# A change to a kernel

A Trainium2 kernel in raw Bass. Each change is traced through the code before it is run; then its result is given, and at the end why.

## The inputs

From the reference program:

~~~python
D_MODEL = 1024
BATCH = 1
SEQ = 256
DEPTH = 2
N_MIXERS = 2
N_HEADS = 16
HEAD_DIM = D_MODEL // N_HEADS
MOBA_BLOCK = 256
MOBA_TOPK = 3
Q_CHUNK = 32
ROPE_THETA = 10000.0
CONV_WIDTH = 3
D_FF = 2816
RMS_EPS = 1e-6
NEG_INF = -1e30
N_CONV_LAYERS = (DEPTH + 1) // 2
N_ATTN_LAYERS = DEPTH // 2
POOL_WINDOWS = (2, 4, 8, 16)
POOL_GROUP = D_MODEL // 8
POOL_WIDTH = POOL_GROUP * len(POOL_WINDOWS)
SSM_D_INNER = D_MODEL
SSM_HEAD_DIM = 64
SSM_HEADS = SSM_D_INNER // SSM_HEAD_DIM
SSM_GROUPS = 2
SSM_STATE = 128
SSM_CONV = 4
SSM_CHUNK = 128
SSM_CONV_DIM = SSM_D_INNER + 2 * SSM_GROUPS * SSM_STATE
EVEN_IN = POOL_WIDTH + SSM_D_INNER + SSM_CONV_DIM + SSM_HEADS
EVEN_MIX = POOL_WIDTH + SSM_D_INNER
FOX_HEADS = 8
FOX_HEAD_DIM = 64
FOX_WIDTH = FOX_HEADS * FOX_HEAD_DIM
MLA_HEADS = 8
MLA_NOPE = 64
MLA_ROPE = 32
MLA_V = 64
MLA_Q_RANK = 512
MLA_KV_RANK = 256
ODD_IN = 3 * FOX_WIDTH + FOX_HEADS + MLA_Q_RANK + MLA_KV_RANK + MLA_ROPE
ATTN_BLOCK = 128
LN_EPS = 1e-5
def setup_inputs(seed=0):
    out = dict(first_inputs(seed))
    for name, value in second_inputs(seed + 1).items():
        if name != "x":
            out[name + "_2"] = value
    return out
def setup_inputs(seed=0):
    import zlib
    import numpy as np
    out = dict(_drawn_inputs(seed))
    spreads = {}
    factors = {'ffn_norm': 3.149,
     'pool_scale_2': 3.271,
     'conv_b_2': 8.0,
     'q_norm_w_2': 8.0,
     'kv_norm_w_2': 8.0,
     'fgate_b_2': 36.136}
    for name, (base, spread) in spreads.items():
        noise = np.random.default_rng([zlib.crc32(name.encode()), seed]).standard_normal(out[name].shape)
        drawn = base * np.exp(spread * noise) if base else spread * noise
        out[name] = __import__('jax').numpy.asarray(drawn.astype(out[name].dtype))
    for name, factor in factors.items():
        out[name] = (out[name] * factor).astype(out[name].dtype)
    return out
~~~

## The kernel

This version passes the check below. Parts that the changes do not touch are left out, as marked.

~~~python
import itertools
from contextlib import ExitStack
import numpy as np
import concourse.bass as bass
from concourse import mybir
F32 = mybir.dt.float32
F32R = mybir.dt.float32r
ACT = mybir.ActivationFunctionType
ALU = mybir.AluOpType
AX_X = mybir.AxisListType.X
D, S, FF = 1024, 256, 2816
CW = 2048
NRAW, NHI, NLO = 4, 5, 4
# ... lines 14 to 16 left out
    def f(stage, name, layer, c0, n=256, pad=None):
# ... lines 18 to 36 left out
    for half in range(2):
        for part in range(3):
# ... lines 39 to 64 left out
PLAN = weight_plan()
CHUNKS = {}
for _i, _p in enumerate(PLAN):
    CHUNKS.setdefault(_p[0], []).append(_i)
PER = {stage: PLAN[c[0]][6] for stage, c in CHUNKS.items()}
KTS = {stage: len(c) * PER[stage] for stage, c in CHUNKS.items()}
HEADED = ("ffn0", "ffn1", "ffn2", "ffn3")
LAST = {stage: 3 if stage == "down3" else 2 for stage in PER}
WIDE = HEADED + ("sc",)
# ... lines 74 to 100 left out
    for name, half in (("rope", 32), ("rope2", 16)):
# ... lines 102 to 113 left out
ALPHA = float((2 * 2) ** 0.25)
# ... lines 115 to 155 left out
    steps, stage = [], None
# ... lines 157 to 180 left out
def end_steps(stage, b):
    kts = range(KTS[stage] - LAST[stage] * PER[stage], KTS[stage])
# ... lines 183 to 187 left out
    for n, kt in enumerate(kts):
# ... lines 189 to 200 left out
def head_steps(h, b):
    stage = f"head_{h}" if h in HEADED else h
    lo = [("lo", stage, kt, 0) for kt in range(8)]
# ... lines 204 to 220 left out
def ffn_steps(q, b):
    out = head_steps(f"ffn{q}", b - 1)
    for n in range(2, 22):
        out += [("f", f"ffn{q}", n, 0)] + [("headturn", f"ffn{q}", 1)] * (n == 2) + [("f", f"ffn{q}", n, 1)]
        done = (0, 1, 2) if n == 2 else (n,)
# ... lines 226 to 235 left out
    for kt in range(22 - 2 * LAST[f"down{q}"]):
# ... lines 237 to 252 left out
    for kt in range(4):
# ... lines 254 to 263 left out
STEPS = all_steps()
# ... lines 265 to 268 left out
        _, stage, kt, t = s
# ... lines 270 to 273 left out
        _, stage, t, j, kt = s
        return kt == KTS[stage] - 1 or ((t, j) == (1, 1) and kt % PER[stage] == PER[stage] - 1)
    return False
T_AT = {s: n + 1 for n, s in enumerate(x for x in STEPS if releases(x))}
# ... lines 278 to 293 left out
class Seq:
    def __init__(self, eng, sem):
        self.eng, self.sem, self.n, self.past = eng, sem, 0, {}
    def wait_ge(self, sem, value):
        if self.past.get(sem.name, 0) < value:
            self.past[sem.name] = value
            self.eng.wait_ge(sem, value)
    def own(self, instruction):
        instruction.then_inc(self.sem, 1)
        self.n += 1
# ... lines 304 to 319 left out
def program(nc, ctx, wts, vec, cst, rows, small, pw, x_in, out):
    sem = lambda name: ctx.enter_context(nc.semaphore(name))
# ... lines 322 to 325 left out
    wraw = fixed.take([128, NRAW, CW])
    wh = fixed.take([128, NHI, CW], F32R)
    wl = fixed.take([128, NLO, CW], F32R)
    X = fixed.take([128, 2, D])
    XN = fixed.take([128, 2, D])
# ... lines 331 to 340 left out
    st = fixed.take([128, 64])
    mhalf = fixed.take([128, 2])
    mix_base = (fixed.at + ALIGN - 1) // ALIGN * ALIGN
    ps = ctx.enter_context(nc.psum_tensor("ps", [128, 8, 512], F32))
# ... lines 345 to 354 left out
    def half_of(j):
        return slice(j * 512, (j + 1) * 512)
    def tok(t):
        return slice(t * 128, (t + 1) * 128)
# ... lines 359 to 377 left out
    zS = XN
# ... lines 379 to 410 left out
    lf = area.take([128, 16])
    f_soft = [area.take([128, 16]) for _ in range(5)]
    turned_at = area_at(xt_at)
    qmT, kmT = turned_at.take([96, 8, S]), turned_at.take([96, 8, S])
    Mo_h, Mo_l = odd_q.take([128, 4, S], F32R), odd_q.take([128, 4, S], F32R)
    Oh, Ol = area_at(grow_at).take([128, 4, S], F32R), area_at(brow_at).take([128, 4, S], F32R)
    cqkv = [[XN[:, t, 0:512] for t in range(2)], [XN[:, t, 512:768] for t in range(2)]]
    qm = [XN[:, t, 0:768] for t in range(2)]
    odd_tmp = [XN[:, 0, 768 + 128 * i:896 + 128 * i].rearrange("p (h d) -> p h d", d=16) for i in range(2)]
    krt, kr2 = (XN[:, 1, 768 + 64 * i:832 + 64 * i].rearrange("p (t d) -> p t d", d=32) for i in range(2))
    s_rawread = sem("s_first_half_read")
    s_x = [sem("s_x0_loaded"), sem("s_x1_loaded")]
    s_id, s_in, s_row = sem("s_identity_loaded"), sem("s_constants_loaded"), sem("s_rows_loaded")
    s_vec, s_full = sem("s_vectors_loaded"), sem("s_first_x_copied")
    s_first = [sem(f"s_first_weights{n}_loaded") for n in range(2)]
    s_zeros = sem("s_zeros_made")
    s_raw = [sem(f"s_weights{i}_loaded") for i in range(NRAW)]
    s_hi, s_lo = sem("s_weights_hi"), sem("s_weights_lo")
    s_f, s_t = sem("s_f_chunk_done"), sem("s_t_chunk_done")
    s_half = sem("s_half_made")
    s_add, s_sq, s_stats, s_pow = sem("s_residual"), sem("s_squared"), sem("s_stats"), sem("s_rsqrt")
    s_diag, s_rrm, s_rr = sem("s_first_rsqrt_spread"), sem("s_first_rsqrt_rows"), sem("s_first_scale_made")
    s_cs, s_ones = sem("s_sc_c_scaled"), sem("s_ones_made")
    s_norm, s_turn, s_xh, s_xl = sem("s_normed"), sem("s_turned"), sem("s_x_hi"), sem("s_x_lo")
    s_out = sem("s_stored")
    s_sc_c, s_sc_v, s_sc_tap = sem("s_sc_c"), sem("s_sc_cv"), sem("s_sc_tap")
    s_sc_p, s_sc_h, s_sc_l = sem("s_sc_product"), sem("s_sc_hi"), sem("s_sc_lo")
    s_sc_half, s_sc_wide = sem("s_sc_low_half_copied"), sem("s_sc_wide_summed")
    s_tap, s_cv, s_silu = sem("s_ffn_tap"), sem("s_ffn_conv"), sem("s_ffn_silu")
    s_wide, s_half_out = sem("s_ffn_wide_summed"), sem("s_ffn_wide_half_copied")
# ... lines 441 to 474 left out
    def split_at(i):
        return i + 1
    def used(i):
        stage, form = PLAN[i][0], PLAN[i][1]
        c = CHUNKS[stage].index(i)
        if form == "F":
            return s_f, F_AT[stage, c + (2 if stage[:3] == "ffn" else 1 if stage == "even" else 0)]
        kt = (c + 1) * PER[stage] - 1
        if stage in ENDED and kt >= KTS[stage] - LAST[stage] * PER[stage]:
            return s_t, T_AT["part", stage, 1, 1, kt]
        return s_t, T_AT["t", stage, kt, 1]
# ... lines 486 to 545 left out
    def t_bank(stage, t, j):
        if stage in ("z1", "z2"):
            return 3 * t if stage == "z1" else 1 + t
        return T_BANK[stage] + t if stage in T_BANK else 2 * t + j
# ... lines 550 to 552 left out
        if stage in T_BANK or stage in ("z1", "z2"):
# ... lines 554 to 563 left out
        if stage in ("q0", "k0"):
# ... lines 565 to 585 left out
        kt = (valued_from(16 * a + last) - 16 * a) // 2
# ... lines 587 to 591 left out
        kt = kt if a == 0 else kt % 4
# ... lines 593 to 596 left out
    def t_in(stage, kt, lo):
        if stage == "sc_out":
            return (Ml if lo else Mh)[:, kt, :]
        if stage[:4] == "down":
            return (HTl if lo else HTh)[:, kt, :]
        if stage in ("moba_out", "odd_out"):
            return head_out(int(stage == "odd_out"), kt, lo)
        if stage == "even_out":
            return ((Pl if lo else Ph)[:, kt, :]) if kt < 4 else (XTl if lo else XTh)[:, kt - 4, :]
        if stage == "uq":
            return (CQl if lo else CQh)[:, kt, :]
        if stage == "ukv":
            return (CKl if lo else CKh)[:, kt, :]
        return (XTl if lo else XTh)[:, kt, :]
    def t_ready(stage, kt):
        if stage == "sc_out":
            return s_sc_l, kt // 2 + 1
        if stage[:4] == "down":
            return s_hl, 11 * int(stage[4]) + kt // 2 + 1
        if stage in ("moba_out", "odd_out"):
            return s_ol, valued_at(16 * (stage == "odd_out") + 2 * kt + 1)
        if stage == "even_out":
            return (s_pl, kt + 1) if kt < 4 else (s_yt, (kt - 4) // 2 + 1)
        if stage in ("uq", "ukv"):
            return s_lat, 3 if stage == "ukv" else kt // 2 + 1
        return x_ready(t_norm(stage), kt)
# ... lines 623 to 670 left out
    def qk_of(a, h, is_q, cols):
        if a == 0:
            return (qT if is_q else kT)[64 * (h % 2):64 * (h % 2) + 64, h // 2, cols]
        if h < 8:
            return (qh if is_q else kh)[:, h, cols]
        return (qmT if is_q else kmT)[:, h - 8, cols]
    def att_scale(a, h):
        return float(96) ** -0.5 if a == 1 and h >= 8 else 0.125
    def acc(t, j):
        return ps[:, 2 * t + j, :]
    def turned(t, j):
        return ps[:, 4 + 2 * t + j, :].rearrange("p (k s) -> p k s", k=4)
    def xt_of(x, t, j):
        return x[:, 4 * j:4 * j + 4, tok(t)]
# ... lines 685 to 690 left out
    def rows_of(t, j):
        return X[:, t, half_of(j)]
    def pe_program():
        mm, turn = nc.tensor.matmul, nc.tensor.transpose
        def f_block(stage, n, blk):
            i = f_chunk(stage, n)
            width, bank, b = PLAN[i][5], f_bank(stage, n), f_ready(stage)
            H = wh[:, i % NHI, 0:8 * width].rearrange("p (k n) -> p k n", k=8)
            L = wl[:, i % NLO, 0:8 * width].rearrange("p (k n) -> p k n", k=8)
            o, c = ps[:, bank, blk * S:(blk + 1) * S], slice(blk * 128, (blk + 1) * 128)
            if blk == 0:
                pe.wait_ge(*((s_hi, split_at(i)) if stage in WIDE else (s_lo, split_at(i))))
                pe.wait_ge(*f_bank_free(stage, n))
            if stage in WIDE:
                order = (4, 5, 6, 7, 0, 1, 2, 3) if (stage, n) == ("sc", 1) else range(8)
                last = order[7]
                blocks = (blk,) if stage in HEADED and n == 2 else (0, 1) if blk == 0 else ()
                cols = [slice(0, 128), slice(128, 256)]
                for m in blocks:
                    for kt in order[:7]:
                        pe.wait_ge(*x_ready(b, kt))
                        mm(ps[:, bank + m, :], H[:, kt, cols[m]], XT[:, kt, :, :].rearrange("p c s -> p (c s)"),
                           start=kt == order[0], stop=False)
                pe.wait_ge(s_lo, split_at(i))
                pe.wait_ge(*x_ready(b, last))
                for m in blocks:
                    for kt in order:
                        mm(ps[:, bank + m, 0:S], L[:, kt, cols[m]], XTh[:, kt, :], start=False, stop=False)
                for m in blocks:
                    ins = mm(ps[:, bank + m, :], H[:, last, cols[m]], XT[:, last, :, :].rearrange("p c s -> p (c s)"),
                             start=False, stop=True)
                if blocks and blocks[-1] == 1:
                    ins.then_inc(s_f, 1)
                return
            for k0 in (0, 4):
                if k0 == 4:
                    pe.wait_ge(s_lo, split_at(i))
                for kt in range(k0, k0 + 4):
                    pe.wait_ge(s_xh, xh_at(b, 1, kt // 4))
                    mm(o, H[:, kt, c], XTh[:, kt, :], start=kt == 0, stop=False)
                    mm(o, L[:, kt, c], XTh[:, kt, :], start=False, stop=False)
                for kt in range(k0, k0 + 4):
                    pe.wait_ge(*x_ready(b, kt))
                    ins = mm(o, H[:, kt, c], XTl[:, kt, :], start=False, stop=kt == 7)
            if blk == width // 128 - 1:
                ins.then_inc(s_f, 1)
        def first_half(quarter):
            W = wraw[:, 0, 0:CW // 2].rearrange("p (k n) -> p k n", k=4)
            pe.wait_ge(*f_bank_free("sc", 0))
            pe.wait_ge(s_first[quarter], 16)
            for blk in range(2):
                for kt in (2 * quarter, 2 * quarter + 1):
                    ins = mm(ps[:, blk, 0:S], W[:, kt, blk * 128:(blk + 1) * 128], XF[:, kt, :], start=kt == 0, stop=False)
            ins.then_inc(s_rawread, 1)
        def second_half():
            H = wh[:, 0, :].rearrange("p (k n) -> p k n", k=8)
            L = wl[:, 0, :].rearrange("p (k n) -> p k n", k=8)
            for w, x in ((H, XTh), (H, XTl), (L, XTh)):
                pe.wait_ge(*((s_hi, 1) if w is H else (s_lo, 1)))
                pe.wait_ge(*((s_xh, xh_at(0, 1, 1)) if x is XTh else (s_xl, xl_at(0, 1, 1))))
                for blk in range(2):
                    for kt in range(4, 8):
                        ins = mm(ps[:, blk, 0:S], w[:, kt, blk * 128:(blk + 1) * 128], x[:, kt, :], start=False,
                                 stop=w is L and kt == 7)
            ins.then_inc(s_f, 1)
        def t_part(step, stage, kt, t, js, passes=(0, 1, 2)):
            per = PER[stage]
            i, k, cols = CHUNKS[stage][kt // per], kt % per, t_cols(stage)
            n = PLAN[i][5]
            H = wh[:, i % NHI, 0:n * per].rearrange("p (k n) -> p k n", k=per)
            L = wl[:, i % NLO, 0:n * per].rearrange("p (k n) -> p k n", k=per)
            hi, lo = t_in(stage, kt, False)[:, tok(t)], t_in(stage, kt, True)[:, tok(t)]
            pe.wait_ge(s_lo, split_at(i))
            one_tile = stage[:4] == "head" or stage in ("q0", "z0", "cq")
            if one_tile:
                pe.wait_ge(s_xh, xh_at(t_norm(stage), t, kt // 4))
            else:
                pe.wait_ge(*t_ready(stage, kt))
            for part in passes:
                a, w = ((hi, H), (hi, L), (lo, H))[part]
                if one_tile and part == 2:
                    pe.wait_ge(s_xl, xl_at(t_norm(stage), t, kt // 4))
                for j in js:
                    if kt == 0 and part == 0:
                        pe.wait_ge(*t_bank_free(stage, t, j))
                    c0, c1 = cols[j]
                    ins = mm(ps[:, t_bank(stage, t, j), 0:c1 - c0], a, w[:, k, c0:c1],
                             start=kt == 0 and part == 0, stop=kt == KTS[stage] - 1 and part == 2)
            if releases(step):
                ins.then_inc(s_t, 1)
        def turn_rows(b, t, j):
            bank, src = 4 + 2 * t + j, (X if b >= 4 or b == 0 else XN)[:, t, half_of(j)]
            if b > 0:
                pe.wait_ge(*turn_bank_free(b, bank))
                pe.wait_ge(s_norm, normed_at(b, t, j))
            else:
                pe.wait_ge(s_id, 16)
                pe.wait_ge(s_x[t], 16)
            for i in range(4):
                ins = turn(ps[:, bank, tok(i)], src[:, tok(i)], ident)
            ins.then_inc(s_turn, 1)
        def head_turned(stage, t):
            pe.wait_ge(*head_copied(stage, t))
            for i in range(4):
                if i % 2 == 0:
                    pe.wait_ge(*acc_free(f_ready(stage), 1, i // 2))
                ins = turn(head_bank(t, i), head_rows(t)[:, tok(i)], ident)
            ins.then_inc(s_headt, 1)
        def scores(a, h):
# ... lines 800 to 811 left out
            for t, c0, c1 in ((0, 0, 128), (1, 128, 384)):
                for i in heads:
                    ins = mm(ps[:, 4 + i % 2, c0:c1], qk_of(a, i, True, tok(t)), qk_of(a, i, False, slice(0, c1 - c0)),
# ... lines 815 to 817 left out
        def turn_probs(s, a, h):
# ... lines 819 to 821 left out
            for c in range(3):
                ins = turn(ps[:, 6, tok(c)], Pb[:, h % 4, tok(c)], ident)
            ins.then_inc(s_pt, 1)
        def values(a, last):
            PT, first = ATT_MEM[a][1], valued_from(16 * a + last) - 16 * a
# ... lines 827 to 830 left out
            if a == 0:
                pe.wait_ge(s_vc, 2 * (last // 8) + 2)
            else:
                pe.wait_ge(*((s_vf, 2) if last < 8 else (s_kva, 2)))
            pe.wait_ge(s_ptc, 16 * a + last + 1)
            for n, h in enumerate(range(first, last, 2)):
                for kt, q, p in ((0, slice(0, 256), slice(0, 256)), (1, slice(128, 256), slice(256, 384))):
                    for i in (h, h + 1):
                        ins = mm(ps[64 * (i % 2):64 * (i % 2) + 64, 7, n * S + q.start:n * S + q.stop],
                                 value_of(a, i, kt), PT[:, i % 4, p], start=kt == 0, stop=kt == 1)
            ins.then_inc(s_pv, 1)
        def cross(s, half, is_q, i0):
            pe.wait_ge(*six_free(s))
            pe.wait_ge(s_rope, max(ROPE_AT["rope", half, is_q, t] for t in range(2)))
            for i in range(2):
                for t in range(2):
                    c0 = 512 * (1 - is_q) + (2 * i0 + i) * 128
                    ins = turn(ps[:, 6, i * S + t * 128:i * S + (t + 1) * 128], XN[:, t, c0:c0 + 128], ident)
            ins.then_inc(s_cross, 1)
        def even_step(name, *k):
# ... lines 851 to 853 left out
            if name == "mix":
# ... lines 855 to 857 left out
                mm(ps[:, bank, 0:S], pwt[:, g, :], summed(2 * (g % 2) + (g + 1) % 2), start=True,
                   stop=True).then_inc(s_mix, 1)
            elif name == "ends":
                pe.wait_ge(s_dready, 1)
                mm(ps[:, bank, 0:16], GT, da[:, 0:16], start=True, stop=True)
                mm(ps[:, bank, 16:32], U, da[:, 16:32], start=True, stop=True).then_inc(s_endm, 1)
# ... lines 864 to 880 left out
            elif name == "decay":
                n = k[0]
                pe.wait_ge(s_after, 1)
                for part, spread in enumerate((s_spread, s_spread_lo)):
                    pe.wait_ge(spread, n + 1)
                    ins = mm(ps[:, bank, :], GTr[:], uda[:, part].rearrange("p i l -> p (i l)"),
                             start=part == 0, stop=part == 1)
                ins.then_inc(s_decm, 1)
            elif name == "state":
# ... lines 890 to 892 left out
                mm(ps[:, bank, :], Btok[:, tok(g)], xdec[:, half_of(g)], start=True, stop=True).then_inc(s_stm, 1)
            elif name == "ysum":
# ... lines 895 to 898 left out
                for i in range(4):
                    h = 8 * g + 4 * q + i
                    ins = mm(ps[:, bank, i * 64:(i + 1) * 64], ex[:, n % 2, i, :], xdt[:, c, h * 64:(h + 1) * 64],
                             start=True, stop=True)
                ins.then_inc(s_ym, 1)
            elif name == "yoff":
# ... lines 905 to 907 left out
                mm(ps[:, bank, 0:256], xb[:, 10 + g, 128:256], prev[:, h0 * 64:(h0 + 4) * 64], start=True,
                   stop=True).then_inc(s_yom, 1)
            elif name == "yt":
                pe.wait_ge(s_gn, 2)
                for i in range(2):
                    for t in range(2):
                        ins = turn(ps[:, bank, i * S + t * 128:i * S + (t + 1) * 128],
                                   xtok[:, t, tok(2 * k[0] + i)], ident)
                ins.then_inc(s_ytm, 1)
        def latent(k):
# ... lines 918 to 920 left out
            for i in range(2):
                for t in range(2):
                    ins = turn(ps[:, bank, i * S + t * 128:i * S + (t + 1) * 128],
                               cqkv[k // 2][t][:, tok(2 * (k % 2) + i)], ident)
            ins.then_inc(s_latm, 1)
        def forget_sums():
            pe.wait_ge(s_lf, 1)
            pe.wait_ge(s_xl, xl_at(6, 1, 0))
            mm(ps[0:8, 6, 0:S], lf[:, 0:8], UO, start=True, stop=False)
            mm(ps[0:8, 6, 128:S], lf[:, 8:16], U, start=False, stop=True).then_inc(s_fcm, 1)
# ... lines 931 to 944 left out
        for s in STEPS:
            kind, k = s[0], s[1:]
            if kind == "f":
                if k[:2] == ("sc", 0):
                    second_half()
                else:
                    f_block(*k)
            elif kind == "t":
                t_part(s, *k, js=range(len(t_cols(k[0]))))
            elif kind == "hi":
                t_part(s, *k, js=[0], passes=(0, 1))
            elif kind == "lo":
                t_part(s, *k, js=[0], passes=(2,))
            elif kind == "headturn":
                head_turned(*k)
            elif kind == "part":
                t_part(s, k[0], k[3], k[1], [k[2]])
            elif kind == "turn":
                turn_rows(*k)
            elif kind == "turn0":
                turn_rows(0, *k)
            elif kind == "first":
                first_half(*k)
            elif kind == "scale":
                t = k[0]
                pe.wait_ge(s_full, 4)
                pe.wait_ge(s_diag, t + 1)
                turn(ps[:, 7, tok(t)], diag[:, t, :], ident).then_inc(s_rrm, 1)
            elif kind == "warmup":
                pe.wait_ge(s_zeros, 1)
                for _ in range(k[0]):
                    mm(ps[:, 0, 0:256], Mh[:, 0, 0:128], Mh[:, 0, :], start=True, stop=True)
# ... lines 977 to 992 left out
    def act_program():
        copy, activation = nc.scalar.copy, nc.scalar.activation
        nxt = [NHI]
        def hi(i):
            if i >= len(PLAN):
                return
            w, r, k = PLAN[i][5] * PLAN[i][6], i % NRAW, i % NHI
            act.wait_ge(s_raw[r], 16 * (i // NRAW + 1))
            if i >= NHI:
                act.wait_ge(*used(i - NHI))
            copy(wh[:, k, 0:w], wraw[:, r, 0:w]).then_inc(s_hi, 1)
        def first_hi():
            sl = slice(CW // 2, CW)
            act.wait_ge(s_raw[0], 16)
            copy(wh[:, 0, sl], wraw[:, 0, sl]).then_inc(s_hi, 1)
        def squared(b, t, j):
            act.wait_ge(s_add, 4 * (b - 1) + 2 * t + j + 1)
            activation(acc(t, j), rows_of(t, j), ACT.Square,
                       accum_out=st[:, 4 * t + j:4 * t + j + 1]).then_inc(s_sq, 1)
        def first_tap(dst, src, name, col, done, bias=None):
            for blk in range(2):
                sl = slice(blk * S, (blk + 1) * S)
                if bias is None:
                    activation(dst[:, sl], src[:, sl], ACT.Copy, scale=vcol(name, col + blk)).then_inc(done, 1)
                else:
                    activation(dst[:, sl], src[:, sl], ACT.Identity, scale=vcol(name, col + blk),
                               bias=vcol(bias[0], bias[1] + blk)).then_inc(done, 1)
# ... lines 1020 to 1026 left out
        def low_half(q, n):
# ... lines 1028 to 1031 left out
            copy(conv_in(q, n).rearrange("p (a s) -> p a s", a=2), ps[:, bank:bank + 2, S:2 * S]).then_inc(s_half_out, 1)
        def sc_low_half(n, dst):
            bank = f_bank("sc", n)
            act.wait_ge(s_f, F_AT["sc", n])
            copy(dst[:, n // 3 % 2, :].rearrange("p (a s) -> p a s", a=2), ps[:, bank:bank + 2, S:2 * S]).then_inc(s_sc_half, 1)
# ... lines 1037 to 1048 left out
        def product_hi(q, m):
            act.wait_ge(s_pr, 11 * q + m + 1)
            copy(pair(HTh, m), yu[:, m % 2, :]).then_inc(s_hh, 1)
        def exps(a, h):
            H, (Pb, _, sc), k = 16 * a + h, ATT_MEM[a], h % 4
            act.wait_ge(s_nmax, H + 1)
            activation(Pb[:, k, 0:128], Pb[:, k, 0:128], ACT.Exp, bias=sc[:, k, 0:1], scale=-1.0,
                       accum_out=sc[:, k, 4:5])
            activation(Pb[:, k, 128:384], Pb[:, k, 128:384], ACT.Exp, bias=sc[:, k, 1:2], scale=-1.0,
                       accum_out=sc[:, k, 5:6]).then_inc(s_exp, 1)
        def copy_probs(a, h):
# ... lines 1060 to 1062 left out
            copy(ATT_MEM[a][1][:, h % 4, :], ps[:, 6, 0:384]).then_inc(s_ptc, 1)
        def heads_hi(a, last):
            act.wait_ge(s_pv, valued_at(16 * a + last))
            copy(heads_out(a, last, False), heads_sum(a, last)).then_inc(s_oh, 1)
        def copy_cross(s, half, is_q, i0):
            s3 = ps[:, 6, :].rearrange("p (a b) -> p a b", a=2)
            i1 = 4 * half + 2 * i0
            act.wait_ge(s_cross, CROSS_AT[s])
            if is_q:
                copy(qT[:, i1:i1 + 2, :], s3).then_inc(s_crossed, 1)
            else:
                copy(kT[:, i1:i1 + 2, :], s3).then_inc(s_crossed, 1)
        def copy_values(stage, v, c0, done):
            act.wait_ge(s_t, t_end(stage))
            for t in range(2):
                copy(v[:, t, c0:c0 + 512], ps[:, t_bank(stage, t, 0), :]).then_inc(done, 1)
# ... lines 1079 to 1083 left out
        def scaled_hi(dst, src, kts, name, done):
            for n, kt in enumerate(kts):
                ins = activation(dst(kt), src[:, n * S:(n + 1) * S], ACT.Copy, scale=vcol(name, kt))
            ins.then_inc(done, 1)
        def even_step(name, *k):
# ... lines 1089 to 1111 left out
            elif name == "ends":
                act.wait_ge(s_dready, 1)
                copy(GTr[:], GT).then_inc(s_after, 1)
# ... lines 1115 to 1128 left out
            elif name == "btok":
                act.wait_ge(s_btm, 1)
                copy(Btok[:], ps[:, bank, 0:256]).then_inc(s_bt, 1)
            elif name == "xtok":
                g, t = k
                act.wait_ge(s_xtm, 2 * g + t + 1)
                copy(xtok[:, t, half_of(g)], ps[:, bank, :]).then_inc(s_xtok, 1)
# ... lines 1136 to 1148 left out
            elif name == "state":
                act.wait_ge(s_stm, k[0] + 1)
                copy(prev[:, half_of(k[0])], ps[:, bank, :]).then_inc(s_prev, 1)
            elif name == "zsilu":
                half, t = k
                c0, n = ((0, 496), (496, 264), (760, 264))[half]
                act.wait_ge(s_t, T_AT["lo", "z0", 7, 0] if half == t == 0 else t_end(f"z{half}"))
                if half == 0:
                    act.wait_ge(s_dtadd, t + 1)
                activation(zS[:, t, c0:c0 + n], ps[:, t_bank(f"z{half}", t, 0), 0:n], ACT.Silu).then_inc(s_zs, 1)
            elif name == "gate":
                for t in range(2):
                    act.wait_ge(s_gate, t + 1)
                    activation(xdt[:, t, :], xtok[:, t, :], ACT.Square, accum_out=st[:, t:t + 1]).then_inc(s_gsq, 1)
# ... lines 1163 to 1165 left out
        def odd_step(name, *k):
            if name == "lsq":
                x, t = k
                n, c = (512, 256)[x], 40 + 2 * x + t
                act.wait_ge(s_t, T_AT["lo", "cq", 7, 0] if (x, t) == (0, 0) else t_end(("cq", "ckv")[x]))
                if x:
                    act.wait_ge(s_fin, 2)
                activation(cqkv[x][t], ps[:, 2 - 2 * x + t, 0:n], ACT.Square,
                           accum_out=st[:, c:c + 1]).then_inc(s_lsq, 1)
# ... lines 1175 to 1182 left out
            elif name == "queries":
                t = k[0]
                act.wait_ge(s_latm, 3)
                act.wait_ge(s_t, T_AT["t", "uq", 3, t])
                copy(qm[t].rearrange("p (a h d) -> p a h d", a=2, d=96)[:, :, :, 0:64],
                     ps[:, 2 * t:2 * t + 2, 0:384].rearrange("p a (h d) -> p a h d", d=96)[:, :, :, 0:64]
                     ).then_inc(s_qa, 1)
            elif name == "kvs":
# ... lines 1191 to 1193 left out
                act.wait_ge(s_t, T_AT["t", "ukv", 1, t])
                b2 = ps[:, 2 * t:2 * t + 2, :]
                k3 = km[:, t, :].rearrange("p (h d) -> p h d", d=96)
                copy(k3[:, :, 0:64], b2.rearrange("p a (h c d) -> p (a h) c d", c=2, d=64)[:, :, 0, :]
                     ).then_inc(s_ka, 1)
                copy(vm[:, t, :].rearrange("p (h d) -> p h d", d=64),
                     b2.rearrange("p a (h c d) -> p (a h) c d", c=2, d=64)[:, :, 1, :]).then_inc(s_kva, 1)
            elif name == "across":
                a, i = k
                act.wait_ge(s_acm, ACROSS_AT["across", a, i])
                copy((kmT if a else qmT)[:, 2 * i:2 * i + 2, :].rearrange("p a b -> p (a b)"),
                     ps[0:96, 6, :]).then_inc(s_ac, 1)
            elif name in ("qcopy", "kcopy"):
# ... lines 1207 to 1210 left out
                d4 = (kh if is_k else qh)[0:64, 4 * m:4 * m + 4, :].rearrange("p (a c) s -> p a c s", c=2)
                copy(d4[:, :, 0, :], s3[0:64])
                copy(d4[:, :, 1, :], s3[64:128]).then_inc(s_kc if is_k else s_qc, 1)
            elif name == "vfcopy":
                copy_values("vf", vf, 0, s_vf)
        for s in STEPS:
            kind, k = s[0], s[1:]
            if kind in ("pump", "pump_hi"):
                hi(nxt[0])
                nxt[0] += 1
            elif kind == "whi":
                if k[0] == 0:
                    first_hi()
                else:
                    hi(k[0])
            elif kind == "square":
                t = k[0]
                act.wait_ge(s_x[t], 16)
                for j in range(2):
                    activation((cv if t else cS)[:, j, :], X[:, t, half_of(j)], ACT.Square,
                               accum_out=st[:, 4 * t + j:4 * t + j + 1]).then_inc(s_sq, 1)
            elif kind == "warmup":
                if k[0] == WARM_START:
                    first = slice(CST["ident"], NCST)
# ... lines 1235 to 1239 left out
            elif kind == "add":
                if k[0] < 5:
                    squared(*k)
            elif kind == "diag":
# ... lines 1244 to 1246 left out
                activation(diag[:, t, :], ones[:], ACT.Copy, scale=st[:, 60 + t:61 + t]).then_inc(s_diag, 1)
            elif kind == "turned0":
                t, j = k
                act.wait_ge(s_full, 2 * j + t + 1)
                copy(xt_of(XTh, t, j), XF[:, 4 * j:4 * j + 4, tok(t)]).then_inc(s_xh, 1)
            elif kind == "turn":
                b, t, j = k
                act.wait_ge(s_turn, xh_at(b, t, j))
                copy(xt_of(XTh, t, j), turned(t, j)).then_inc(s_xh, 1)
            elif kind == "evict":
                stage, t = k
                act.wait_ge(s_t, T_AT[("lo", f"head_{stage}", 7, 0) if t == 0 else ("t", f"head_{stage}", 7, 1)])
                act.wait_ge(s_turn, xh_at(f_ready(stage), 0, t))
                copy(head_rows(t), ps[:, t, :]).then_inc(s_headc, 1)
# ... lines 1261 to 1277 left out
            elif kind == "sc_b":
# ... lines 1279 to 1283 left out
                copy(pair(Mh, m), prod[:, m % 2, :]).then_inc(s_sc_h, 1)
# ... lines 1285 to 1307 left out
    def dve_program():
        tt, ts, stt = nc.vector.tensor_tensor, nc.vector.tensor_scalar, nc.vector.scalar_tensor_tensor
        nxt = [NLO]
        def lo(i):
            if i >= len(PLAN):
                return
            w, r, h, k = PLAN[i][5] * PLAN[i][6], i % NRAW, i % NHI, i % NLO
            if i >= NLO:
                dve.wait_ge(*used(i - NLO))
            dve.wait_ge(s_hi, split_at(i))
            tt(wl[:, k, 0:w], wraw[:, r, 0:w], wh[:, h, 0:w].bitcast(F32), ALU.subtract).then_inc(s_lo, 1)
        def first_lo():
            sl = slice(CW // 2, CW)
            dve.wait_ge(s_hi, 1)
            tt(wl[:, 0, sl], wraw[:, 0, sl], wh[:, 0, sl].bitcast(F32), ALU.subtract).then_inc(s_lo, 1)
        def sc_wide_sum(n, dst):
            d = dst[:, n // 3 % 2, :].rearrange("p (a s) -> p a s", a=2)
            bank = f_bank("sc", n)
            dve.wait_ge(s_sc_half, n)
            tt(d, ps[:, bank:bank + 2, 0:S], d, ALU.add).then_inc(s_sc_wide, 1)
        def added(b, t, j):
            xs, c = rows_of(t, j), st[:, 4 * t + j:4 * t + j + 1]
            stage = END_STAGE[b]
            dve.wait_ge(s_t, T_AT["part", stage, t, j, KTS[stage] - 1])
            if b >= 5:
                o = st[:, 16 * t + 6 * j:16 * t + 6 * j + 6]
                rs = XN[:, t, half_of(j)]
                stt(out=rs, in0=xs, scalar=ALPHA, in1=acc(t, j), op0=ALU.mult, op1=ALU.add).then_inc(s_add, 1)
                dve.wait_ge(s_add, 4 * (b - 1) + 2 * t + j + 1)
                dve.own(nc.vector.bn_stats(out=o, in_=rs))
                return
            if b == 1:
                stt(out=xs, in0=acc(t, j), scalar=st[:, 60 + t:61 + t], in1=xs, op0=ALU.mult, op1=ALU.add).then_inc(s_add, 1)
            else:
                tt(xs, acc(t, j), xs, ALU.add).then_inc(s_add, 1)
            if j == 0:
                dve.wait_ge(s_sq, 4 * b + 2 * t + 1)
                dve.own(ts(c, c, 1.0 / D, RMS_EPS, ALU.mult, ALU.add))
        def stats(b, t):
            if b < 5:
                c = [st[:, 4 * t + i:4 * t + i + 1] for i in range(2)]
                dve.wait_ge(s_sq, 4 * b + 2 * t + 2)
                dve.settle()
                stt(out=c[1], in0=c[1], scalar=1.0 / D, in1=c[0], op0=ALU.mult, op1=ALU.add).then_inc(s_stats, 1)
                return
            dve.settle()
            dve.own(nc.vector.bn_aggr(out=st[:, 16 * t + 12:16 * t + 14], in_=st[:, 16 * t:16 * t + 12]))
            dve.settle()
            sq = st[:, 16 * t + 13:16 * t + 14]
            ts(sq, sq, LN_EPS, None, ALU.add).then_inc(s_stats, 1)
        def normed(b, t, j):
            sl = half_of(j)
            xs, rs = X[:, t, sl], XN[:, t, sl]
            dve.wait_ge(s_row, row_at(b))
            if b < 5:
                dve.wait_ge(s_pow, 2 * b + t + 1)
                stt(out=xs if b == 4 else rs, in0=xs, scalar=st[:, 4 * t + 1:4 * t + 2], in1=grow[:, sl],
                    op0=ALU.mult, op1=ALU.mult).then_inc(s_norm, 1)
                return
            sq = st[:, 16 * t + 13:16 * t + 14]
            dve.settle()
            dve.wait_ge(s_pow, 2 * b + t + 1)
            stt(out=xs, in0=xs, scalar=sq, in1=brow[:, sl], op0=ALU.mult, op1=ALU.add).then_inc(s_norm, 1)
        def centred(b, t, j):
            sl = half_of(j)
            dve.wait_ge(s_row, row_at(b))
            dve.settle()
            dve.own(stt(out=X[:, t, sl], in0=XN[:, t, sl], scalar=st[:, 16 * t + 12:16 * t + 13], in1=grow[:, sl],
                        op0=ALU.subtract, op1=ALU.mult))
        def other_taps(dst, src, name, col, stride, taps, tapped, done):
            for n in range(1, taps):
                for blk in range(2):
# ... lines 1380 to 1383 left out
                    ins = stt(out=o, in0=src[:, blk * S:(blk + 1) * S - n],
                              scalar=vcol(name, col + blk + (taps - 1 - n) * stride), in1=o, op0=ALU.mult, op1=ALU.add)
                    if done and (n, blk) == (taps - 1, 1):
                        ins.then_inc(done, 1)
                    else:
                        dve.own(ins)
        def split(parts, hi_sem, hi_at, done):
            dve.wait_ge(hi_sem, hi_at)
            for src, hi, lo_, scale in parts:
                if scale is None:
                    ins = tt(lo_, src, hi.bitcast(F32), ALU.subtract)
                else:
                    ins = stt(out=lo_, in0=src, scalar=scale, in1=hi.bitcast(F32), op0=ALU.mult, op1=ALU.subtract)
            ins.then_inc(done, 1)
# ... lines 1398 to 1413 left out
        def wide_sum(q, n):
# ... lines 1415 to 1417 left out
            if q < 2:
                u = conv_in(q, n).rearrange("p (a s) -> p a s", a=2)
                dve.wait_ge(s_half_out, 20 * q + n - 1)
                tt(u, ps[:, bank:bank + 2, 0:S], u, ALU.add).then_inc(s_wide, 1)
# ... lines 1422 to 1426 left out
        def maxima(a, h):
            H, (Pb, _, sc), k, bank = 16 * a + h, ATT_MEM[a], h % 4, 4 + h % 2
            dve.wait_ge(s_score, H + 1)
            if h >= 4:
                dve.wait_ge(s_pnorm, H - 3)
                dve.wait_ge(s_pt, H - 3)
            for sl, masked, col in ((slice(0, 128), MASK[:, 128:256], 0), (slice(128, 384), MASK, 1)):
                ins = nc.vector.tensor_tensor_reduce(
                    out=Pb[:, k, sl], in0=ps[:, bank, sl], in1=masked, scale=-att_scale(a, h), scalar=3.0e38,
                    op0=ALU.add, op1=ALU.min, accum_out=sc[:, k, col:col + 1])
            ins.then_inc(s_nmax, 1)
        def normalise(a, h):
            H, (Pb, _, sc), k = 16 * a + h, ATT_MEM[a], h % 4
            dve.wait_ge(s_exp, H + 1)
# ... lines 1441 to 1443 left out
            ts(Pb[:, k, 128:384], Pb[:, k, 128:384], sc[:, k, 7:8], None, ALU.mult).then_inc(s_pnorm, 1)
        def rope_half(src, dst, heads, half, tab, t, tmp, done):
# ... lines 1446 to 1459 left out
            else:
                ins.then_inc(done, 1)
        def softplus(call, x, bufs):
# ... lines 1463 to 1467 left out
            ts(u[:], e[:], 1.0, None, ALU.add).then_inc(s_soft_v, 1)
# ... lines 1469 to 1482 left out
        def rms(t, dst, src, n, col, squared_, stats_, powed, done, at):
            c = st[:, col:col + 1]
            dve.wait_ge(squared_, at)
            ts(c, c, 1.0 / n, RMS_EPS, ALU.mult, ALU.add).then_inc(stats_, 1)
            dve.wait_ge(powed, at)
            ts(dst, src, c, None, ALU.mult).then_inc(done, 1)
        def even_step(name, *k):
# ... lines 1490 to 1497 left out
            elif name == "dtin":
                t = k[0]
                dve.wait_ge(s_t, t_end("z0") if t else T_AT["lo", "z0", 7, 0])
                tt(da[:, 16 * t:16 * t + 16], ps[:, t_bank("z0", t, 0), 496:512], sm[:, 0:16], ALU.add).then_inc(s_dtadd, 1)
# ... lines 1502 to 1550 left out
            elif name == "ysum":
                n = k[0]
                g, c, q = n // 4, n // 2 % 2, n % 2
                sl = slice((8 * g + 4 * q) * 64, (8 * g + 4 * q + 4) * 64)
                dve.wait_ge(s_ym, n + 1)
                dve.wait_ge(s_xd, 2 * g + c + 1)
                tt(xtok[:, c, sl], ps[:, bank, 0:256], xtok[:, c, sl], ALU.add).then_inc(s_ysum, 1)
            elif name == "yoff":
                n = k[0]
                h0, i = 8 * (n // 4) + 4 * (n % 2), YOFF.index(n) + 1
                sl = slice(h0 * 64, (h0 + 4) * 64)
# ... lines 1562 to 1569 left out
                tt(xtok[:, 1, sl], xtok[:, 1, sl], yo[:, i % 2, :], ALU.add).then_inc(s_yadd, 1)
# ... lines 1571 to 1581 left out
        def odd_step(name, *k):
            if name == "lrms":
# ... lines 1584 to 1586 left out
                ts(cqkv[x][t], ps[:, 2 - 2 * x + t, 0:(512, 256)[x]], st[:, c:c + 1], None, ALU.mult).then_inc(s_lrms, 1)
            elif name == "latent":
                h_, l_, wname = ((CQh, CQl, "q_norm_w_2"), (CKh, CKl, "kv_norm_w_2"))[k[0] // 2]
                kts = (2 * (k[0] % 2), 2 * (k[0] % 2) + 1)
                split([(ps[:, (7, 4, 5)[k[0]], i * S:(i + 1) * S], h_[:, kt, :], l_[:, kt, :], vcol(wname, kt))
                       for i, kt in enumerate(kts)], s_lath, k[0] + 1, s_lat)
            elif name == "forget":
                dve.wait_ge(s_t, t_end("ckv"))
                tt(lf[:].rearrange("p (t c) -> p t c", t=2), ps[:, 0:2, 288:296],
                   sm[:, 48:56].unsqueeze(1).to_broadcast([128, 2, 8]), ALU.add).then_inc(s_fin, 1)
                nc.vector.tensor_copy(krt, ps[:, 0:2, 256:288]).then_inc(s_fin, 1)
            elif name == "fsoft":
                dve.wait_ge(s_fin, 1)
                softplus(1, lf[:], f_soft)
                dve.own(ts(lf[:], lf[:], 0.0, None, ALU.min))
# ... lines 1602 to 1629 left out
        for s in STEPS:
            kind, k = s[0], s[1:]
            if kind in ("pump", "pump_lo"):
                lo(nxt[0])
                nxt[0] += 1
            elif kind == "wlo":
                if k[0] == 0:
                    first_lo()
                else:
                    lo(k[0])
            elif kind == "square":
                t = k[0]
                c = [st[:, 4 * t + i:4 * t + i + 1] for i in range(2)]
                dve.wait_ge(s_sq, 2 * t + 2)
                dve.own(ts(c[0], c[0], 1.0 / D, RMS_EPS, ALU.mult, ALU.add))
                dve.settle()
                stt(out=c[1], in0=c[1], scalar=1.0 / D, in1=c[0], op0=ALU.mult, op1=ALU.add).then_inc(s_stats, 1)
            elif kind == "vectors":
                dve.wait_ge(s_vec, 16)
            elif kind == "mask":
                dve.wait_ge(s_in, 32)
            elif kind == "add":
                added(*k)
            elif kind == "stats":
                stats(*k)
            elif kind == "norm":
                normed(*k)
            elif kind == "centre":
                centred(*k)
            elif kind == "rest":
                b, t, j = k
                dve.wait_ge(s_xh, xh_at(b, t, j))
                x = XF[:, 4 * j:4 * j + 4, tok(t)] if b == 0 else turned(t, j)
                tt(xt_of(XTl, t, j), x, xt_of(XTh, t, j).bitcast(F32), ALU.subtract).then_inc(s_xl, 1)
            elif kind == "scale":
                if k[0] == 1:
                    dve.wait_ge(s_rrm, 2)
                    dve.own(nc.vector.tensor_copy(rr[:], ps[:, 7, 0:S]))
                    dve.settle()
                    tt(rr[:], rr[:], rr[:], ALU.mult).then_inc(s_rr, 1)
            elif kind == "full":
                t, j = k
                dve.wait_ge(s_turn, turned_at(0, t, j))
                tt(XF[:, 4 * j:4 * j + 4, tok(t)], turned(t, j), GAIN[:, 4 * j:4 * j + 4].unsqueeze(2).to_broadcast([128, 4, 128]),
                   ALU.mult).then_inc(s_full, 1)
            elif kind == "sc_c":
# ... lines 1676 to 1682 left out
                else:
                    dve.wait_ge(s_f, F_AT["sc", 0])
# ... lines 1685 to 1712 left out
            elif kind == "rope":
                half, is_q, t = k
                dve.wait_ge(s_t, t_end(("k", "q")[is_q] + str(half)))
                if half:
# ... lines 1717 to 1719 left out
                c0 = 512 * (1 - is_q)
                rope_half(ps[:, t_bank(("k", "q")[is_q] + str(half), t, 0), :].rearrange("p (h d) -> p h d", d=64),
                          XN[:, t, c0:c0 + 512].rearrange("p (h d) -> p h d", d=64), 8, 32, ROPE, t, rot_tmp, s_rope)
# ... lines 1723 to 1735 left out
    def pool_program():
        tt, copy, memset = nc.gpsimd.tensor_tensor, nc.gpsimd.tensor_copy, nc.gpsimd.memset
# ... lines 1738 to 1741 left out
        def rsqrt(c, done):
            pool.wait_ge(s_half, 1)
            tt(c, c, mhalf[:, 0:1], ALU.pow).then_inc(done, 1)
        def pool_sums(g):
# ... lines 1746 to 1758 left out
            pool.own(tt(dst[:, 0:16], src[:, 0:16], cnt, ALU.mult))
# ... lines 1760 to 1766 left out
        def fill(dst, value, done):
            memset(dst, value).then_inc(done, 1)
        for s in STEPS:
            kind, k = s[0], s[1:]
            if kind == "rows":
# ... lines 1772 to 1779 left out
                elif b == 7:
                    pool.wait_ge(s_t, T_AT["t", "odd_out", 3, 1])
                load_rows(b)
            elif kind == "square":
                pool.wait_ge(s_stats, k[0] + 1)
                pool.wait_ge(s_half, 1)
                tt(st[:, 60 + k[0]:61 + k[0]], st[:, 4 * k[0] + 1:4 * k[0] + 2], mhalf[:, 0:1], ALU.pow).then_inc(s_pow, 1)
            elif kind == "stats":
# ... lines 1788 to 1790 left out
                rsqrt(st[:, c:c + 1], s_pow)
# ... lines 1792 to 1805 left out
            elif kind == "gate":
                for t in range(2):
                    pool.wait_ge(s_gst, t + 1)
                    rsqrt(st[:, t:t + 1], s_gpow)
            elif kind == "lsq":
# ... lines 1811 to 1813 left out
                pool.own(nc.gpsimd.tensor_scalar(st[:, c:c + 1], st[:, c:c + 1], 1.0 / (512, 256)[x], RMS_EPS, ALU.mult, ALU.add))
                pool.settle()
                rsqrt(st[:, c:c + 1], s_lpow)
# ... lines 1817 to 1822 left out
    def sp_program():
        dma = nc.sync.dma_start
        nxt = [2 * NRAW]
        def load(i):
            if i >= len(PLAN):
                return
            w, k = PLAN[i][5] * PLAN[i][6], i % NRAW
            if i >= NRAW:
                sp.wait_ge(s_hi, split_at(i - NRAW))
                sp.wait_ge(s_lo, split_at(i - NRAW))
            if i == NRAW:
                sp.wait_ge(s_rawread, 2)
            dma(wraw[:, k, 0:w], wts[i, :, 0:w]).then_inc(s_raw[k], 16)
        dma(X[:, 0, :], x_in[0, tok(0), :]).then_inc(s_x[0], 16)
        dma(X[:, 1, :], x_in[0, tok(1), :]).then_inc(s_x[1], 16)
        for c0, c1, done in ((0, 512, s_first[0]), (512, 1024, s_first[1]), (1024, CW, s_raw[0])):
            dma(wraw[:, 0, c0:c1], wts[0, :, c0:c1]).then_inc(done, 16)
        load(1)
        dma(vecs[:], vec).then_inc(s_vec, 16)
        for i in range(2, NRAW):
            load(i)
        dma(cs[:, 0:CST["ident"]], cst[:, 0:CST["ident"]]).then_inc(s_in, 16)
        dma(sm[:], small.partition_broadcast(128)).then_inc(s_in, 16)
        for s in STEPS:
            kind, k = s[0], s[1:]
            if kind in ("pump", "pump_hi"):
                load(nxt[0])
                nxt[0] += 1
# ... lines 1851 to 1853 left out
            elif kind == "pool_weights":
                sp.wait_ge(*x_ready(4, 7))
                dma(pwt[:], pw).then_inc(s_pw, 16)
            elif kind == "fcrows":
                sp.wait_ge(s_fill, 2)
                sp.wait_ge(s_fc, 1)
                dma(qh[64:65, :, :], fc[:]).then_inc(s_fcq, 16)
                sp.wait_ge(s_fc, 2)
                dma(kh[65:66, :, :], fc2[:]).then_inc(s_fck, 16)
            elif kind == "norm" and k[0] == 8:
                _, t, j = k
                sp.wait_ge(s_norm, normed_at(8, t, j))
                dma(out[0, tok(t), half_of(j)], X[:, t, half_of(j)]).then_inc(s_out, 16)
# ... lines 1867 to 1872 left out
def layout(i):
    wts = np.zeros((len(PLAN), 128, CW), np.float32)
    for n, (_, _, name, layer, cols, width, nk, k0) in enumerate(PLAN):
        names = name if isinstance(name, tuple) else (name,)
        dst = wts[n, :, 0:width * nk].reshape(128, nk, width)
        at = 0
        for part, (c0, m) in enumerate(cols):
            w = i[names[part % len(names)]][layer]
            blk = w[k0 * 128:(k0 + nk) * 128, c0:c0 + m]
# ... lines 1882 to 1894 left out
    return dict(wts=wts, vec=vec, cst=cst, rows=rows, small=small, pw=pw,
# ... lines 1896 to 1907 left out
~~~

## The check

Each version is built for the chip and then run in the instruction-level simulator with its race detector on. The run must end, and the outputs must be finite and agree with the reference within bounds. A version can fail by a data race, a semaphore race, a deadlock, NaN or inf, wrong values, a read of memory that it has not written, or a refusal by the build. The simulator fills memory that was never written with NaN and refuses most reads of bytes that still belong to an earlier tile.

## Change 1, to the kernel above

~~~diff
--- before.py
+++ after.py
@@ -420,6 +420,7 @@
     krt, kr2 = (XN[:, 1, 768 + 64 * i:832 + 64 * i].rearrange("p (t d) -> p t d", d=32) for i in range(2))
     s_rawread = sem("s_first_half_read")
     s_x = [sem("s_x0_loaded"), sem("s_x1_loaded")]
+    s_most, s_last = sem("s_most_of_the_last_projection"), sem("s_last_residuals")
     s_id, s_in, s_row = sem("s_identity_loaded"), sem("s_constants_loaded"), sem("s_rows_loaded")
     s_vec, s_full = sem("s_vectors_loaded"), sem("s_first_x_copied")
     s_first = [sem(f"s_first_weights{n}_loaded") for n in range(2)]
@@ -778,6 +779,21 @@
                              start=kt == 0 and part == 0, stop=kt == KTS[stage] - 1 and part == 2)
             if releases(step):
                 ins.then_inc(s_t, 1)
+        def last_part(half):
+            kts = (KTS["down3"] - 2, KTS["down3"] - 1)
+            i = CHUNKS["down3"][kts[0] // PER["down3"]]
+            n = PLAN[i][5]
+            H = wh[:, i % NHI, 0:n * 2].rearrange("p (k n) -> p k n", k=2)
+            L = wl[:, i % NLO, 0:n * 2].rearrange("p (k n) -> p k n", k=2)
+            pe.wait_ge(s_lo, split_at(i))
+            for kt in kts:
+                pe.wait_ge(*t_ready("down3", kt))
+                hi, lo = t_in("down3", kt, False)[:, tok(1)], t_in("down3", kt, True)[:, tok(1)]
+                c0 = 512 + 256 * half
+                for a, w in ((hi, H), (hi, L), (lo, H)):
+                    ins = mm(ps[:, t_bank("down3", 1, 1), 256 * half:256 * half + 256], a, w[:, kt - kts[0], c0:c0 + 256],
+                             start=False, stop=kt == kts[1] and a is lo)
+            ins.then_inc(s_t if half else s_most, 1)
         def turn_rows(b, t, j):
             bank, src = 4 + 2 * t + j, (X if b >= 4 or b == 0 else XN)[:, t, half_of(j)]
             if b > 0:
@@ -958,7 +974,10 @@
             elif kind == "headturn":
                 head_turned(*k)
             elif kind == "part":
-                t_part(s, k[0], k[3], k[1], [k[2]])
+                if k[:3] == ("down3", 1, 1) and k[3] >= KTS["down3"] - 2:
+                    last_part(k[3] - KTS["down3"] + 2)
+                else:
+                    t_part(s, k[0], k[3], k[1], [k[2]])
             elif kind == "turn":
                 turn_rows(*k)
             elif kind == "turn0":
@@ -1330,7 +1349,7 @@
             stage = END_STAGE[b]
             dve.wait_ge(s_t, T_AT["part", stage, t, j, KTS[stage] - 1])
             if b >= 5:
-                o = st[:, 16 * t + 6 * j:16 * t + 6 * j + 6]
+                o = st[:, 16 * t + 6 * j:16 * t + 6 * j + 6] if (b, t) != (8, 1) else st[:, 32 + 6 * j:38 + 6 * j]
                 rs = XN[:, t, half_of(j)]
                 stt(out=rs, in0=xs, scalar=ALPHA, in1=acc(t, j), op0=ALU.mult, op1=ALU.add).then_inc(s_add, 1)
                 dve.wait_ge(s_add, 4 * (b - 1) + 2 * t + j + 1)
@@ -1343,6 +1362,14 @@
             if j == 0:
                 dve.wait_ge(s_sq, 4 * b + 2 * t + 1)
                 dve.own(ts(c, c, 1.0 / D, RMS_EPS, ALU.mult, ALU.add))
+        def last_added():
+            for half, last in ((0, (s_most, 1)), (1, (s_t, T_AT["part", "down3", 1, 1, KTS["down3"] - 1]))):
+                cols = slice(512 + 256 * half, 768 + 256 * half)
+                dve.wait_ge(*last)
+                stt(out=XN[:, 1, cols], in0=X[:, 1, cols], scalar=ALPHA, in1=acc(1, 1)[:, 256 * half:256 * half + 256],
+                    op0=ALU.mult, op1=ALU.add).then_inc(s_last, 1)
+                dve.wait_ge(s_last, half + 1)
+                dve.own(nc.vector.bn_stats(out=st[:, 38 + 6 * half:44 + 6 * half], in_=XN[:, 1, cols]))
         def stats(b, t):
             if b < 5:
                 c = [st[:, 4 * t + i:4 * t + i + 1] for i in range(2)]
@@ -1351,7 +1378,8 @@
                 stt(out=c[1], in0=c[1], scalar=1.0 / D, in1=c[0], op0=ALU.mult, op1=ALU.add).then_inc(s_stats, 1)
                 return
             dve.settle()
-            dve.own(nc.vector.bn_aggr(out=st[:, 16 * t + 12:16 * t + 14], in_=st[:, 16 * t:16 * t + 12]))
+            groups = st[:, 32:50] if t else st[:, 0:12]
+            dve.own(nc.vector.bn_aggr(out=st[:, 16 * t + 12:16 * t + 14], in_=groups))
             dve.settle()
             sq = st[:, 16 * t + 13:16 * t + 14]
             ts(sq, sq, LN_EPS, None, ALU.add).then_inc(s_stats, 1)
@@ -1649,7 +1677,10 @@
             elif kind == "mask":
                 dve.wait_ge(s_in, 32)
             elif kind == "add":
-                added(*k)
+                if k == (8, 1, 1):
+                    last_added()
+                else:
+                    added(*k)
             elif kind == "stats":
                 stats(*k)
             elif kind == "norm":
~~~

### Trace

1. The diff, hunk by hunk.
 - Two semaphores are added, `s_most` and `s_last`.
 - `last_part(half)` on the PE redoes the last two k-tiles of down3 for (t, j) = (1, 1). It works in column halves of `t_bank("down3", 1, 1)` and increments `s_most` (half 0) or `s_t` (half 1).
 - The "part" dispatch calls `last_part` for those two k-tiles.
 - `added` moves the `bn_stats` output for (b, t) = (8, 1) to `st[:, 32 + 6 * j:38 + 6 * j]`.
 - `last_added` on the DVE makes the residual in two 256-column pieces, with statistics in st 38:44 and 44:50.
 - `stats` reads `groups = st[:, 32:50] if t else st[:, 0:12]` for every b of at least 5.
 - The "add" dispatch calls `last_added` for (8, 1, 1).

2. PE arithmetic. KTS["down3"] is 22, because `ffn_steps` uses `range(22 - 2 * LAST[...])` with PER 2. So `kts` = (20, 21), which form one chunk i with n = 1024 and k = 2. Half 0 runs at step kt 20 and half 1 at kt 21. Half 0 covers weight columns 512:768 into bank columns 0:256, and half 1 covers 768:1024 into 256:512. Each half runs both k-tiles and the three products hi·H, hi·L, lo·H. Together these are the products that `t_part` made for kt 20 and 21.
 Is accumulation disturbed? All twelve matmuls have `start=False`, and kt 0 opened the bank over all 512 columns. The stop flag falls on the last product of each half. Under the Trainium skill's PSUM page last_mm has no observable effect on hardware, so stopping half 0 early costs nothing there. On hardware the sums are complete.

3. Does the PE still increment `s_t` as often as `T_AT` counts? For parts, `releases` returns true at kt == 21, or for (1, 1) at odd kt. Step kt 20 is even, so it released nothing, and half 0 now increments `s_most` alone. Step kt 21 released once, and half 1 increments `s_t` once. The counts agree. The weight slot is freed through `used` by ("part", "down3", 1, 1, 21), still the last reader of the chunk.

4. Does another wait need the `s_add` increment that (8, 1, 1) no longer makes? That was number 4·7 + 2 + 1 + 1 = 32, and its printed waiter was inside `added` for the same call. `squared` runs only for b < 5. No printed wait remains. Inside `last_added`, `s_last` goes to 1 and then 2, and each `bn_stats` waits for its own residual. Those waits close the same-engine read after write.

5. The moved statistics at b = 8. For (8, 1, 0), o is st 32:38. The two pieces of (8, 1, 1) write 38:44 and 44:50. The groups hold 512, 256 and 256 elements. `bn_stats` records carry their counts in the six-value record that `bn_aggr` combines; the Trainium skill does not say how unequal groups are weighted. The aggregate goes to st 28:30, outside 32:50, and `dve.settle()` comes before it. At b = 8 the bytes are written before they are read.

6. The same `stats` line at other b. The moved output in `added` is guarded by `(b, t) != (8, 1)`, while the moved read is guarded only by `t`. Which b reach it? `if b < 5: ... return` lets b = 5, 6, 7, 8 through. Pool's rows step names "odd_out" at b == 7, the odd mixer uses norm 6, and the store is at norm 8. So the second program's four residual adds are 5 to 8, and both token tiles are needed at each.
 At b = 5, t = 1: j = 0 gives o = st[:, 16:22] and j = 1 gives o = st[:, 22:28]. Then `stats(5, 1)` aggregates st 32:50, not 16:28. The written statistics are not read.

7. What lies in st 32:50 at b = 5? Printed writers of `st` before then are 4t + i for the squares (columns 0, 1, 4 and 5), 60 and 61 for the first scale, t for "gate" (0 and 1), and the LayerNorm columns below 32. "lsq" writes 40 + 2x + t, that is 40 to 43, but in the odd mixer, after b = 6. The new writes at 32:50 come only at b = 8. No printed line writes 32 to 39 or 44 to 49 earlier, and `fixed.take` gives `st` memory without a fill. Some even-layer lines are left out and could touch a column of `st`. None printed does, and such a write would hardly form three valid records.
 The memory therefore holds the simulator's NaN. The mean in st 28 and the variance in st 29 become NaN. `centred` subtracts st 28 from XN and writes X[:, 1, :], then `normed` scales by st 29. Half of the tokens are NaN from the fifth norm, and they feed the odd mixer and the output.

8. A second place: DVE reads bank 3 while the PE writes it. `t_bank` gives 2·1 + 1 = 3, and `acc(1, 1)` is also bank 3. After `s_most`, the DVE reads columns 0:256 while the PE issues six matmuls into columns 256:512. No wait orders these two.
 The Trainium skill's PSUM page says that a TensorE write and a VectorE read of one bank and quadrant collide even at disjoint columns. The existing code keeps engines apart there: `act.wait_ge(s_fin, 2)` precedes ScalarE's read of columns 0:256, in banks whose columns 256:296 the DVE reads. So this is a real conflict, but it comes at the very last projection.

9. Operand legality. `bn_stats` reads 256 elements of SBUF and the `stt` reads one PSUM tensor, within the rule of one PSUM input per VectorE instruction. st has 64 columns and the new ones end at 50. Nothing there is refused.

10. Weighing. Two faults were found. The aggregation of unwritten columns occurs at b = 5 whatever the schedule, long before down3. The bank conflict occurs only at b = 8. The bytes belong to `st` and to no earlier tile, so the visible form should be NaN spreading from `bn_aggr`. The forecast is a failure by NaN, with the PSUM conflict as the next candidate should the simulator report it ahead of non-finite values.

Verdict before the run: it produces NaN or inf (chance of passing: 3 in 100).

### Result

The version read memory that it had not written, or went out of bounds.

~~~text
RuntimeError: Attempt to read data for sbuf tensor t11_60 (id: 17) accessed memory that's uninitialized
~~~

## Trying a fix

Steps 6 and 7 found this fault: `stats(5, 1)` reads unwritten `st[:, 32:50]`. The message's `t11_60` (id 17) is likely `st`. The read needs the writer's `(8, 1)` guard. Step 8's bank 3 overlap is mended too: half 1 uses bank 0 after `s_add` 29.

~~~diff
--- before.py
+++ after.py
@@ -787,4 +787,6 @@
             L = wl[:, i % NLO, 0:n * 2].rearrange("p (k n) -> p k n", k=2)
             pe.wait_ge(s_lo, split_at(i))
+            if half:
+                pe.wait_ge(s_add, 29)
             for kt in kts:
                 pe.wait_ge(*t_ready("down3", kt))
@@ -792,6 +794,6 @@
                 c0 = 512 + 256 * half
                 for a, w in ((hi, H), (hi, L), (lo, H)):
-                    ins = mm(ps[:, t_bank("down3", 1, 1), 256 * half:256 * half + 256], a, w[:, kt - kts[0], c0:c0 + 256],
-                             start=False, stop=kt == kts[1] and a is lo)
+                    ins = mm(ps[:, t_bank("down3", 1 - half, 1 - half), 0:256], a, w[:, kt - kts[0], c0:c0 + 256],
+                             start=half == 1 and kt == kts[0] and a is hi and w is H, stop=kt == kts[1] and a is lo)
             ins.then_inc(s_t if half else s_most, 1)
         def turn_rows(b, t, j):
@@ -1367,6 +1369,9 @@
                 cols = slice(512 + 256 * half, 768 + 256 * half)
                 dve.wait_ge(*last)
-                stt(out=XN[:, 1, cols], in0=X[:, 1, cols], scalar=ALPHA, in1=acc(1, 1)[:, 256 * half:256 * half + 256],
-                    op0=ALU.mult, op1=ALU.add).then_inc(s_last, 1)
+                if half:
+                    tt(XN[:, 1, cols], acc(0, 0)[:, 0:256], XN[:, 1, cols], ALU.add).then_inc(s_last, 1)
+                else:
+                    stt(out=XN[:, 1, half_of(1)], in0=X[:, 1, half_of(1)], scalar=ALPHA, in1=acc(1, 1),
+                        op0=ALU.mult, op1=ALU.add).then_inc(s_last, 1)
                 dve.wait_ge(s_last, half + 1)
                 dve.own(nc.vector.bn_stats(out=st[:, 38 + 6 * half:44 + 6 * half], in_=XN[:, 1, cols]))
@@ -1379,5 +1384,5 @@
                 return
             dve.settle()
-            groups = st[:, 32:50] if t else st[:, 0:12]
+            groups = st[:, 32:50] if (b, t) == (8, 1) else st[:, 16 * t:16 * t + 12]
             dve.own(nc.vector.bn_aggr(out=st[:, 16 * t + 12:16 * t + 14], in_=groups))
             dve.settle()
~~~

Norms 5 to 7 again read the statistics they wrote, and only (8, 1) reads 32:50. Bank 3 is finished at `s_most`; bank 0 is free once the add (8, 0, 0) has raised `s_add` to 29, and its sum is added afterwards. Risks are a deadlock if left-out steps order that add late, the unstopped columns of bank 3, and how `bn_aggr` weighs groups of 512, 256 and 256. A pass is likely. Chance of passing: 80 in 100.

The patched version passed the check.

The run confirms that the patched version reads only written columns, ends and agrees within bounds, not run on a chip. Of its hunks only the `groups` line changes which columns of `st` are read, so that line cures the fault; the split stays. It gives up some freedom: half 1 waits for `s_add` 29, an order resting on left-out steps, and columns 768:1024 take a second add. The bank 0 hunks were not tested alone, so step 8's conflict is not shown as a failure.

## Why change 1 failed

The deciding rule comes from the code and the message: a read may move to new columns only where its write has moved there too, and `fixed.take([128, 64])` fills nothing. Before the change, write and read both went by 16·t for every b from 5 to 8.

A chip would be harmed (not run): nothing there refuses the read, and at b = 5, 6 and 7 token tile 1 would be normalised with whatever lay in st 32:50 instead of its own mean and variance.

The trace in hindsight. The trace had the cause right, but not the predicted form: the run ended at the uninitialised read itself. Steps 6 and 7 decided it. False: step 7, "The mean in st 28 and the variance in st 29 become NaN" and "Half of the tokens are NaN from the fifth norm", and step 10, "the visible form should be NaN spreading from `bn_aggr`" and "The forecast is a failure by NaN"; the read was refused before any NaN result. Step 7 also rested on left-out lines for other writers of `st`; the refusal agrees with it. Step 8's bank 3 conflict was never reached in the failing version, and the patched version lacks it, since half 1 goes to bank 0; no run shows whether the check would have reported it.

To carry over. When a change moves a buffer's write range under a condition on layer and tile, check that every moved read happens only where the new range has been written, and evaluate this for every layer and tile that calls the same helper.
